# A change to a kernel

A Trainium2 kernel in raw Bass. Each change is traced through the code before it is run; then its result is given, and at the end why.

## The inputs

From the reference program:

~~~python
D_MODEL = 1024
BATCH = 1
SEQ = 1024
DEPTH = 1
DEC_BATCH = 8
DEC_SEQ = 8
PAST_LEN = 1024
PAGE_SIZE = 128
D_MIX = D_MODEL
H_DIFF = 4
QK_HEAD_DIM = D_MIX // 16
V_HEAD_DIM = 2 * QK_HEAD_DIM
DIFF_WIDTH = H_DIFF * V_HEAD_DIM
A_GROUPS = 4
A_WIDTH = D_MIX - DIFF_WIDTH
A_GROUP_DIM = A_WIDTH // A_GROUPS
CHUNK = 128
Q_COLS = H_DIFF * 2 * QK_HEAD_DIM
K_COLS = Q_COLS
V_COLS = DIFF_WIDTH
IN_COLS = Q_COLS + K_COLS + V_COLS + 2 * A_WIDTH
D_FF = 11 * D_MODEL // 4
CONV_W = 3
REL_BUCKETS = 32
REL_MAX_EXACT = REL_BUCKETS // 2
REL_MAX_DIST = 128
Q_BLOCK = 128
NORM_EPS = 1e-6
SUBLN_EPS = 1e-5
NEG_INF = -1e30
kernel_name = "hymba_diffattn_chunkmlp_convffn_step"
_drawn_inputs = setup_inputs
def setup_inputs(seed: int = 0) -> dict:
    key = jax.random.key(seed)
    ks = jax.random.split(key, 32)
    f = jnp.float32
    n_pages = PAST_LEN // PAGE_SIZE
    n_pool = (DEC_BATCH * n_pages * 5) // 4
    def nrm(k, shape, scale=1.0):
        return jax.random.normal(k, shape, f) * scale
    def gain(k, shape):
        return 1.0 + 0.05 * jax.random.normal(k, shape, f)
    page_table = jax.random.permutation(ks[5], n_pool)[:DEC_BATCH * n_pages]
    page_table = page_table.reshape(DEC_BATCH, n_pages).astype(jnp.int32)
    return {
        "x_prompt": nrm(ks[0], (BATCH, SEQ, D_MODEL)),
        "x_sample": nrm(ks[1], (DEC_BATCH, DEC_SEQ, D_MODEL)),
        "cache_k": nrm(ks[2], (DEPTH, n_pool, PAGE_SIZE, H_DIFF, 2 * QK_HEAD_DIM)),
        "cache_v": nrm(ks[3], (DEPTH, n_pool, PAGE_SIZE, H_DIFF, V_HEAD_DIM)),
        "state_conv": nrm(ks[4], (DEPTH, DEC_BATCH, CONV_W - 1, 2 * D_FF)),
        "page_table": page_table,
        "rel_bias": nrm(ks[6], (REL_BUCKETS, H_DIFF), 0.5),
        "norm_mix_pre": gain(ks[7], (DEPTH, D_MODEL)),
        "norm_mix_post": gain(ks[8], (DEPTH, D_MODEL)),
        "norm_ffn_pre": gain(ks[9], (DEPTH, D_MODEL)),
        "norm_ffn_post": gain(ks[10], (DEPTH, D_MODEL)),
        "w_in": nrm(ks[11], (DEPTH, D_MODEL, IN_COLS), D_MODEL ** -0.5),
        "lambda_q1": nrm(ks[12], (DEPTH, QK_HEAD_DIM), 0.1),
        "lambda_k1": nrm(ks[13], (DEPTH, QK_HEAD_DIM), 0.1),
        "lambda_q2": nrm(ks[14], (DEPTH, QK_HEAD_DIM), 0.1),
        "lambda_k2": nrm(ks[15], (DEPTH, QK_HEAD_DIM), 0.1),
        "subln_gain": gain(ks[16], (DEPTH, V_HEAD_DIM)),
        "sgu_ln_gain": gain(ks[17], (DEPTH, A_WIDTH)),
        "sgu_ln_bias": nrm(ks[18], (DEPTH, A_WIDTH), 0.02),
        "w_spatial": nrm(ks[19], (DEPTH, A_GROUPS, CHUNK, CHUNK), CHUNK ** -0.5),
        "b_spatial": 1.0 + nrm(ks[20], (DEPTH, A_GROUPS, CHUNK), 0.02),
        "w_out": nrm(ks[21], (DEPTH, D_MIX, D_MODEL), D_MIX ** -0.5),
        "w_up": nrm(ks[22], (DEPTH, D_MODEL, 2 * D_FF), D_MODEL ** -0.5),
        "conv_w": nrm(ks[23], (DEPTH, CONV_W, 2 * D_FF), CONV_W ** -0.5),
        "conv_b": nrm(ks[24], (DEPTH, 2 * D_FF), 0.02),
        "w_down": nrm(ks[25], (DEPTH, D_FF, D_MODEL), D_FF ** -0.5),
    }
def setup_inputs(seed=0):
    import zlib
    import numpy as np
    out = dict(_drawn_inputs(seed))
    spreads = {}
    factors = {'lambda_q2': 64.0,
     'sgu_ln_bias': 2.993,
     'b_spatial': 15.268,
     'conv_b': 3.468,
     'lambda_q1': 4.275,
     'subln_gain': 5.384}
    for name, (base, spread) in spreads.items():
        noise = np.random.default_rng([zlib.crc32(name.encode()), seed]).standard_normal(out[name].shape)
        drawn = base * np.exp(spread * noise) if base else spread * noise
        out[name] = __import__('jax').numpy.asarray(drawn.astype(out[name].dtype))
    for name, factor in factors.items():
        out[name] = (out[name] * factor).astype(out[name].dtype)
    return out
~~~

## The kernel

This version passes the check below. Parts that the changes do not touch are left out, as marked.

~~~python
import math
from contextlib import ExitStack
import numpy as np
import concourse.bass as bass
from concourse import mybir
ALU = mybir.AluOpType
ACT = mybir.ActivationFunctionType
AX = mybir.AxisListType
F32 = mybir.dt.float32
F32R = mybir.dt.float32r
I32 = mybir.dt.int32
P = 128
D = 1024
KD = D // P
SEQ = 1024
QB = SEQ // P
NB, DS = 8, 8
NS = NB * DS
NTOK = NS + SEQ
CW = 364
NPAD = 3 * CW
STEPS = SEQ // P + 1
H, DH, DV = 4, 64, 128
PAGE, NPAGE = 128, 8
FF = 2816
JF = FF // P
AW = 512
AG = 4
# ... lines 29 to 32 left out
BUCKETS, MAX_EXACT, MAX_DIST = 32, 16, 128
LINE = 3 * P - 1
# ... lines 35 to 72 left out
def _program(ctx, nc, x_prompt, x_sample, cache_k, cache_v, state_conv, page_table, rel_bias,
# ... lines 74 to 90 left out
    ACT_BYTES = KD * NPAD * 4
    act_hi = at("act_hi", 0, [P, KD, NPAD], F32R)
    act_lo = at("act_lo", ACT_BYTES, [P, KD, NPAD], F32R)
# ... lines 94 to 96 left out
    gain = keep.put("gain", [P, D])
    sub_gain = keep.put("sub_gain", [P, DV])
# ... lines 99 to 142 left out
    uT = proj.put("uT", [P, AG, NTOK])
# ... lines 144 to 154 left out
    ws_nat = norm.put("ws_nat", [P, AG, P])
    ws_bd = norm.put("ws_bd", [NS, AG, NS])
# ... lines 157 to 159 left out
    bs = gate.put("bs", [P, AG, P])
    bs_smp = gate.put("bs_smp", [P, AG, NB, DS])
    ln_g = gate.put("ln_g", [P, AW])
    ln_b = gate.put("ln_b", [P, AW])
# ... lines 164 to 166 left out
    rel_sb = early.put("rel_sb", [BUCKETS, H])
    rel_rep = early.put("rel_rep", [BUCKETS + 1, H, P])
    lines_sb = early.put("lines_sb", [BUCKETS + 1, LINE])
    line_out = early.put("line_out", [P, H, LINE])
    lam_in = early.put("lam_in", [P, 4, DH])
# ... lines 172 to 221 left out
    wu_raw = split_place.put("wu_raw", [P, 2, KD, P])
    st_nat = split_place.put("st_nat", [P, 6, P])
# ... lines 224 to 230 left out
    wu_hi = ffn.put("wu_hi", [P, 2, KD, P], F32R)
    wu_lo = ffn.put("wu_lo", [P, 2, KD, P], F32R)
# ... lines 233 to 247 left out
    def sem(name):
        return ctx.enter_context(nc.semaphore(name))
# ... lines 250 to 255 left out
    gain_loaded = sem("gain_loaded")
    const_ready = sem("const_ready")
    ssq_ready = sem("ssq_ready")
# ... lines 259 to 263 left out
    w_loaded = [sem(f"w_loaded{i}") for i in range(2)]
    w_hi_ready = sem("w_hi_ready")
    w_lo_ready = sem("w_lo_ready")
# ... lines 267 to 274 left out
    gate_loaded = sem("gate_loaded")
    krow_stored = [sem(f"krow_stored{i}") for i in range(2)]
# ... lines 277 to 282 stand in the diff
    gate_mul = sem("gate_mul")
    gate_hi_ready = sem("gate_hi_ready")
    gate_lo_ready = sem("gate_lo_ready")
    sgu_stored = sem("sgu_stored")
    setup_loaded = sem("setup_loaded")
# ... lines 288 to 316 left out
    GROUPS = [("va", 0), ("va", 1), ("u", 0), ("u", 1), ("k", 0), ("k", 1), ("q", 0), ("q", 1), ("v", 0), ("v", 1)]
# ... lines 318 to 321 left out
    for g, (kind, half) in enumerate(GROUPS):
# ... lines 323 to 399 left out
    st_loaded = sem("st_loaded")
# ... lines 401 to 408 left out
    wu_hi_ready = sem("wu_hi_ready")
    wu_lo_ready = sem("wu_lo_ready")
# ... lines 411 to 427 left out
    cs_stored = sem("cs_stored")
    fout_ready = sem("fout_ready")
    y_stored = sem("y_stored")
    OUT_BASE = 16 * len(GROUPS)
    UP_BASE = OUT_BASE
    NIT = JF // 2
# ... lines 434 to 440 left out
    def load_smp_bias(eng):
        eng.wait_ge(line_stored, 16)
        eng.wait_ge(sbias_zero, 1)
        for b2 in range(2):
            for h in range(H):
                for m in range(2):
                    r = 64 * b2 + 16 * h + 8 * m
                    base = h * P * LINE + P - 1
                    eng.dma_start(smp_bias[r:r + 8, 0:P], bass.AP(toeplitz, base, [[LINE - 1, 8], [1, P]])).then_inc(sbias_loaded, 16)
# ... lines 450 to 455 stand in the diff
        src = w_in[0, 512 * (p % 2):512 * (p % 2 + 1), c0:c0 + GC].rearrange("(k p) c -> p k c", p=P)
        sp.dma_start(w_raw[:, p % 2], src).then_inc(w_loaded[p % 2], 16)
    def act_split_w(act, g):
        for p in (2 * g, 2 * g + 1):
            act.wait_ge(w_loaded[p % 2], 16 * (p // 2 + 1))
            if g >= 2:
                act.wait_ge(job_ready, first_of[g - 1])
            nc.scalar.copy(w_hi[:, g % 2, 4 * (p % 2):4 * (p % 2) + 4, :], w_raw[:, p % 2]).then_inc(w_hi_ready, 1)
    def dve_split_w(dve, g):
        for p in (2 * g, 2 * g + 1):
            ks = slice(4 * (p % 2), 4 * (p % 2) + 4)
            dve.wait_ge(w_hi_ready, p + 1)
            nc.vector.tensor_tensor(w_lo[:, g % 2, ks, :], w_raw[:, p % 2], w_hi[:, g % 2, ks, :].bitcast(F32),
# ... lines 469 to 485 stand in the diff
        sp.dma_start(select_sb[:], select[:, :]).then_inc(sel_loaded, 16)
        sp.dma_start(gain_col, subln_gain.rearrange("a d -> d a")).then_inc(sel_loaded, 16)
# ... lines 488 to 492 left out
        v_jobs = [n for n, job in enumerate(jobs) if job[0] == "v"]
        for i, n in enumerate(v_jobs):
# ... lines 495 to 497 left out
                sp.dma_start(v_out[s], v_all[0:rows(s), s, :]).then_inc(rows_stored, 16)
# ... lines 499 to 505 stand in the diff
                if b >= 1:
# ... lines 507 to 520 left out
        for b in range(1, NB):
# ... lines 522 to 529 left out
        load_values(NB - 1)
        sp.wait_ge(sout_lo_ready, 1)
        sp.dma_start(gain[:], norm_mix_post[0:1, :].to_broadcast([P, D])).then_inc(gain_loaded, 16)
        sp.wait_ge(wo_lo_ready, KD)
        sp.dma_start(gain2[:], norm_ffn_pre[0:1, :].to_broadcast([P, D])).then_inc(gain_loaded, 16)
        for t in range(STEPS + 1):
# ... lines 536 to 539 left out
            if t >= 1:
                sp.wait_ge(xmid_ready, t)
# ... lines 542 to 550 stand in the diff
                for e in range(2):
                    sp.dma_start(wu_raw[:, e], w_up[0, :, FF * e:FF * e + P].rearrange("(k p) c -> p k c", p=P)).then_inc(w_loaded[e], 16)
# ... lines 553 to 555 left out
        sp.dma_start(gain[:], norm_ffn_post[0:1, :].to_broadcast([P, D])).then_inc(gain_loaded, 16)
        def load_ffn(i, first, last):
            for t in range(2 if first else 0, 4):
                sp.wait_ge(wu_lo_ready, 4 * i + t - 1)
                c0 = (t % 2) * FF + P * (t // 2) + 2 * P * i
                src = w_up[0, :, bass.ds(c0, P)].rearrange("(k p) c -> p k c", p=P)
                sp.dma_start(wu_raw[:, t % 2], src).then_inc(w_loaded[t % 2], 16)
            for e in range(2):
                if not first:
# ... lines 565 to 568 left out
        for t in range(STEPS + 1):
# ... lines 570 to 573 left out
            if t >= 1:
                sp.wait_ge(fout_ready, t)
                dst = y_prompt[0, P * (t - 1):P * t, :] if t < STEPS else y_sample.rearrange("b t d -> (b t) d")
# ... lines 577 to 603 stand in the diff
            if kind == "va":
                nc.scalar.activation(va[0:rows(c), c, GC * half:GC * half + GC], PS[0:rows(c), bank_of[n], 0:GC],
                                     ACT.Gelu_apprx_tanh).then_inc(act_took, 1)
            elif kind == "u":
# ... lines 608 to 610 left out
                nc.scalar.activation(uT[:, 2 * half + f, KEPT[c]], PS[:, bank_of[n], 0:w],
                                     ACT.Gelu_apprx_tanh).then_inc(act_took, 1)
            else:
                if c >= 2:
                    act.wait_ge(krow_stored[c % 2], 16 * (c // 2))
                nc.scalar.copy(k_rows[0:rows(c), c % 2, :], PS[0:rows(c), bank_of[n], :]).then_inc(act_took, 1)
                act.wait_ge(act_took, took[n][1])
                act.dma_start(k_out[c], k_rows[0:rows(c), c % 2, :]).then_inc(krow_stored[c % 2], 16)
        def xt_hi(s):
            for h in range(2):
# ... lines 621 to 626 stand in the diff
                act.wait_ge(ssq_ready, s)
            nc.scalar.activation(junk[0:rows(s), :], x_in[0:rows(s), s % 3, :], ACT.Square,
                                 accum_out=ssq[0:rows(s), s:s + 1]).then_inc(ssq_ready, 1)
            if s >= 1:
                xt_hi(s - 1)
            if s == 0:
# ... lines 633 to 638 stand in the diff
        xt_hi(STEPS - 1)
        act.wait_ge(ws_turned, 1)
        nc.scalar.copy(wsT[:], PS[:, 2, :].rearrange("p (g t) -> p g t", g=AG)).then_inc(ws_taken, 1)
        act.wait_ge(ws_turned, 2)
        nc.scalar.copy(wbT[:], PS[0:NS, 3, 0:AG * NS].rearrange("p (g t) -> p g t", g=AG)).then_inc(ws_taken, 1)
        for n in range(STEPS - 3, STEPS):
# ... lines 645 to 651 stand in the diff
                split = g + 1
                act_split_w(act, split)
            if kind in ON_ACT and n >= STEPS:
                take_job(n)
        act.wait_ge(bias_loaded, 16)
# ... lines 657 to 663 stand in the diff
            for t in range(turns(i)):
# ... lines 665 to 667 left out
                w = slice(512 * t, min(512 * (t + 1), P * (i % QB + 1)))
                bank = 4 + (turns_before(i) + t) % 2
                nc.scalar.copy(at_sb[:, i % 2, w], PS[:, bank, 0:w.stop - w.start]).then_inc(at_taken, 1)
# ... lines 671 to 678 left out
        def out_square(i):
# ... lines 680 to 682 left out
            nc.scalar.activation(scratch[:, 0:DV], PS[:, 6, 0:DV], ACT.Square, scale=precip[:, i % 4, 0:1],
                                 accum_out=o_ssq[:, i % 4:i % 4 + 1]).then_inc(osq_ready, 1)
        def out_hi(g):
            act.wait_ge(ot_ready, g + 1)
            c0 = NS + P * OB * (g % (QB // OB))
            nc.scalar.copy(act_hi[:, g * OB // QB, c0:c0 + P * OB], PS[:, 7, :]).then_inc(ot_hi_ready, 1)
        nc.scalar.copy(sq[:], qT[:, :, 0:NS]).then_inc(sqk_ready, 1)
        nc.scalar.copy(sk[:], kT[:, :, 0:NS]).then_inc(sqk_ready, 1)
        for i in range(NSTEP + 4):
# ... lines 692 to 695 left out
            if i < NSTEP:
# ... lines 697 to 702 stand in the diff
            u, p = n // 4, n % 4
# ... lines 704 to 707 left out
            nc.scalar.copy(kt[:, u % 2, :, P * p:P * p + P], src).then_inc(kt_ready[1], 1)
# ... lines 709 to 714 left out
        def smp_take(pr):
# ... lines 716 to 718 left out
            nc.scalar.copy(s_at[:], PS[:, 5, :].rearrange("p (n c) -> p n c", n=NPAGE)).then_inc(sat_taken, 1)
        def smp_take_own(pr):
            act.wait_ge(sat_ready, 2 * pr + 2)
            nc.scalar.copy(s_own[:], PS[0:NS, 5, 0:NS]).then_inc(sat_taken, 1)
        act.wait_ge(ot_lo_ready, NSTEP // OB)
        act.wait_ge(ot_ready, NSTEP // OB)
        for u in range(2 * NB + 1):
            if u < 2 * NB:
# ... lines 727 to 736 left out
        act.wait_ge(osel_ready, NB)
        nc.scalar.activation(s_sq[:], PS[:, 7, 0:H * NS], ACT.Square).then_inc(ssq_s_ready, 1)
        act.wait_ge(sout_ready, 1)
        nc.scalar.copy(act_hi[:, 0:H, 0:NS], s_out[:].rearrange("p (h c) -> p h c", h=H)).then_inc(sout_hi_ready, 1)
        act.wait_ge(wo_loaded, 16 * KD)
        for k in range(KD):
            nc.scalar.copy(wo_hi[:, k, :], wo_raw[:, k, :]).then_inc(wo_hi_ready, 1)
        act.wait_ge(wo_lo_ready, KD)
        def x2_hi(t):
            for h in range(2):
                act.wait_ge(xt_ready, 2 * STEPS + 2 * t + h + 1)
                src = PS[:, 4 + (2 * t + h) % 4, :].rearrange("p (k t) -> p k t", k=4)[:, :, 0:rows(t)]
                nc.scalar.copy(act_hi[:, 4 * h:4 * h + 4, cols(t)], src).then_inc(xt_hi_ready, 1)
        for t in range(STEPS + 1):
            if t < STEPS:
# ... lines 752 to 759 left out
                nc.scalar.activation(junk2[0:r, :], x_mid[0:r, t % 2, :], ACT.Square,
# ... lines 761 to 766 stand in the diff
                n = 4 * i + t + ahead
                act.wait_ge(w_loaded[(t + ahead) % 2], UP_BASE + 8 * (n - (t + ahead) % 2) + 16)
                if ahead == 2:
# ... lines 770 to 777 stand in the diff
            for t in range(4):
                e, half = t // 2, t % 2
                act.wait_ge(up_ready, 4 * i + t + 1)
                if not first or t >= 2:
                    act.wait_ge(tap_ready, 4 * i + t - 1)
                h = h_sb[half]
                nc.scalar.copy(h[:].rearrange("p (c t) -> p c t", c=3), PS[:, 3 * half:3 * half + 3, 0:CW]).then_inc(h_ready, 1)
                nc.scalar.copy(hsw[:, half, e, :, 2:], PS[:, 3 * half, 0:NS].rearrange("p (b q) -> p b q", b=NB)).then_inc(hs_ready, 1)
                if not first or t >= 2:
                    act.wait_ge(prod_ready if half == 0 else g_lo_ready, 2 * i + e)
                act.wait_ge(h_ready, 4 * i + t + 1)
                if half == 0 and (not first or t >= 2):
                    act.wait_ge(silu_ready, 2 * i + e)
                tap, bias = cwi[:, 2, half, e:e + 1], cwi[:, 3, half, e:e + 1]
                nc.scalar.activation(conv[:, half, :], h[:, 0:NTOK], ACT.Identity, bias=bias, scale=tap).then_inc(conv_ready, 1)
                if not (last and t >= 2):
                    split(t, 2)
# ... lines 795 to 797 left out
                else:
                    act.wait_ge(prod_ready, 2 * i + e + 1)
                    if not first:
                        act.wait_ge(down_ready, YJ * i)
                    nc.scalar.copy(g_hi[:, e, :], conv[:, 1, :]).then_inc(g_hi_ready, 1)
                    if t == 1:
                        for k in range(2):
                            act.wait_ge(wd_loaded[k], 16 * i + 16)
                            nc.scalar.copy(wd_hi[:, k, :], wd_raw[:, k, :]).then_inc(wd_hi_ready, 1)
        iterations(act, ffn_act)
        for t in range(STEPS):
# ... lines 809 to 812 left out
            nc.scalar.activation(conv[0:r, 0, 0:D], y_acc[0:r, t, :], ACT.Square, accum_out=ssq[0:r, t:t + 1]).then_inc(ssq_ready, 1)
    @block.gpsimd
    def _(pool):
        nc.gpsimd.memset(ident[:], 0.0).then_inc(const_ready, 1)
        pool.wait_ge(const_ready, 1)
        nc.gpsimd.affine_select(out=ident[:], in_=ident[:], compare_op=ALU.not_equal, fill=1.0, base=0,
                                pattern=[[-1, P]], channel_multiplier=1).then_inc(const_ready, 1)
        nc.gpsimd.memset(small[:], -0.5).then_inc(const_ready, 1)
        nc.gpsimd.memset(smp_bias[:], NEG).then_inc(sbias_zero, 1)
        nc.gpsimd.memset(ws_bd[:], 0.0).then_inc(bd_zero, 1)
        for a in (act_hi, act_lo):
            nc.gpsimd.memset(a[:, :, NTOK:].bitcast(F32), 0.0).then_inc(pad_zero, 1)
        pool.wait_ge(const_ready, 3)
        nc.gpsimd.tensor_copy(identr[:], ident[:]).then_inc(const_ready, 1)
# ... lines 827 to 830 left out
        for s in range(STEPS):
# ... lines 832 to 837 stand in the diff
            nc.gpsimd.affine_select(out=w[:], in_=w[:], compare_op=ALU.is_ge, fill=0.0, base=0,
                                    pattern=[[0, AG], [1, n]], channel_multiplier=-1).then_inc(ws_cut, 1)
        for s in range(STEPS):
# ... lines 841 to 844 left out
            nc.gpsimd.tensor_tensor(va[0:r, s, :], va[0:r, s, :], ln_g[0:r, :], ALU.mult).then_inc(pool_step, 1)
            own_step(pool, pool_step)
            nc.gpsimd.tensor_tensor(va[0:r, s, :], va[0:r, s, :], ln_b[0:r, :], ALU.add).then_inc(vn_ready, 1)
# ... lines 848 to 850 left out
        for i in range(NSTEP):
            c = slice(i % 4, i % 4 + 1)
            pool.wait_ge(osq_ready, i + 1)
            nc.gpsimd.tensor_scalar(o_mean[:, c], o_ssq[:, c], 1.0 / DV, SUBLN_EPS, ALU.mult, ALU.add).then_inc(pool_step, 1)
# ... lines 855 to 859 left out
        nc.gpsimd.tensor_tensor(s_rstd, s_mean, neg_half.to_broadcast([P, 2]), ALU.pow).then_inc(srstd_ready, 1)
        def root2(src, mean, dst, t, src_sem, n, done_sem):
            r, c = rows(t), slice(t, t + 1)
            pool.wait_ge(src_sem, n)
            nc.gpsimd.tensor_scalar(mean[0:r, c], src[0:r, c], 1.0 / D, EPS, ALU.mult, ALU.add).then_inc(pool_step, 1)
# ... lines 865 to 875 left out
        def ffn_pool(i, first, last):
# ... lines 877 to 881 left out
            for half in range(2):
                nc.gpsimd.tensor_copy(hsw[:, half, :, :, 0:2], stT[:, bass.ds(JF * half + 2 * i, 2)]).then_inc(hsp_ready, 1)
        def keep_states(i):
            for half in range(2):
                nc.gpsimd.tensor_copy(stT[:, bass.ds(JF * half + 2 * i, 2)], hsw[:, half, :, :, DS:]).then_inc(cs_kept, 1)
                nc.gpsimd.tensor_copy(cpT[:, bass.ds(JF * half + 2 * i, 2)], cpw[:, half]).then_inc(cs_kept, 1)
# ... lines 888 to 897 left out
        for t in range(STEPS):
# ... lines 899 to 901 left out
            nc.gpsimd.tensor_scalar(mean_sq[0:r, c], ssq[0:r, c], 1.0 / D, EPS, ALU.mult, ALU.add).then_inc(pool_step, 1)
# ... lines 903 to 908 left out
    def _(dve):
        dve.wait_ge(gain_loaded, 16)
        def bias_tables():
            nc.vector.memset(rel_rep[:], 1.0).then_inc(rep_ready, 1)
            dve.wait_ge(setup_loaded, 16 * 7)
            dve.wait_ge(rep_ready, 1)
            for h in range(H):
                nc.vector.tensor_copy(rel_rep[0:BUCKETS, h, :], rel_sb[:, h:h + 1].to_broadcast([BUCKETS, P])).then_inc(rep_ready, 1)
            nc.vector.tensor_tensor(lam_prod[:], lam_in[:, 0:2, :], lam_in[:, 2:4, :], ALU.mult).then_inc(lam_step, 1)
            nc.vector.tensor_scalar(sub_gain[:], sub_gain[:], 1.0 - LAM_INIT, None, ALU.mult).then_inc(lam_step, 1)
            dve.wait_ge(lam_step, 2)
            dve.wait_ge(const_ready, 3)
# ... lines 921 to 925 left out
        def xt_lo(s):
            for h in range(2):
                src = PS[:, (2 * s + h) % 4, :].rearrange("p (k t) -> p k t", k=4)[:, :, 0:rows(s)]
                dve.wait_ge(xt_hi_ready, 2 * s + h + 1)
                nc.vector.tensor_tensor(act_lo[:, 4 * h:4 * h + 4, cols(s)], src,
                                        act_hi[:, 4 * h:4 * h + 4, cols(s)].bitcast(F32),
                                        ALU.subtract).then_inc(xt_lo_ready, 1)
        for s in range(STEPS):
# ... lines 934 to 937 left out
            nc.vector.scalar_tensor_tensor(x_nrm[0:r, s % 2, :], x_in[0:r, s % 3, :], rstd[0:r, s:s + 1],
                                           gain[0:r, :], ALU.mult, ALU.mult).then_inc(nrm_ready, 1)
            if s >= 1:
                xt_lo(s - 1)
            if s == 0:
                bias_tables()
# ... lines 944 to 955 stand in the diff
            dve.wait_ge(act_took, STEPS + s + 1)
# ... lines 957 to 959 left out
        def center(s):
            r = rows(s)
            dve.wait_ge(ln_rstd_ready, s + 1)
            nc.vector.tensor_scalar(va[0:r, s, :], va[0:r, s, :], ln_mv[0:r, s, 0:1], ln_rstd[0:r, s:s + 1],
                                    ALU.subtract, ALU.mult).then_inc(vc_ready, 1)
        for n, (kind, g, half, f, c) in enumerate(jobs):
            if g > split - 1 and g + 1 < len(GROUPS) and g + 1 > split:
                split = g + 1
                dve_split_w(dve, split)
# ... lines 969 to 977 left out
            if kind in ("q", "k"):
                w = KEPT[c].stop - KEPT[c].start
                dst = (qT if kind == "q" else kT)[:, 2 * half + f, KEPT[c]]
                if kind == "q":
                    nc.vector.tensor_scalar(dst, PS[:, bank_of[n], 0:w], DH ** -0.5, None, ALU.mult).then_inc(dve_took, 1)
                else:
                    nc.vector.tensor_copy(dst, PS[:, bank_of[n], 0:w]).then_inc(dve_took, 1)
            elif kind == "gate":
                s, w = c, rows(c)
# ... lines 987 to 992 stand in the diff
                nc.vector.tensor_tensor(g_sum[:, s % 2, :, 0:w], ps, b_of, ALU.add).then_inc(dve_took, 1)
                dve.wait_ge(dve_took, took[n][1])
                nc.vector.tensor_tensor(uT[:, :, cols(s)], g_sum[:, s % 2, :, 0:w], uT[:, :, cols(s)],
                                        ALU.mult).then_inc(gate_mul, 1)
            else:
                r = rows(c)
                vh = slice(GC * half, GC * half + GC)
                if c == 0 and half == 1:
                    dve.wait_ge(bias_hi_ready, 1)
                    nc.vector.tensor_tensor(bias_lo[:], bias_raw[:], bias_hi[:].bitcast(F32),
                                            ALU.subtract).then_inc(bias_lo_ready, 1)
# ... lines 1004 to 1006 left out
                nc.vector.tensor_copy(v_all[0:r, c, vh], PS[0:r, bank_of[n], 0:GC]).then_inc(dve_took, 1)
# ... lines 1008 to 1016 stand in the diff
            nc.vector.tensor_reduce(nmax[:, i % 4, m:m + 1], src, AX.X, ALU.max, negate=True).then_inc(nmax_ready, 1)
# ... lines 1018 to 1029 left out
        def out_norm(i):
# ... lines 1031 to 1033 left out
            nc.vector.scalar_tensor_tensor(o_nrm[:, i % QB, :], PS[:, 6, 0:DV], o_fac[:, i % 4:i % 4 + 1], sub_gain[:],
                                           ALU.mult, ALU.mult).then_inc(onrm_ready, 1)
        def out_lo(g):
            dve.wait_ge(ot_hi_ready, g + 1)
            c0 = NS + P * OB * (g % (QB // OB))
            dst = slice(c0, c0 + P * OB)
            nc.vector.tensor_tensor(act_lo[:, g * OB // QB, dst], PS[:, 7, :], act_hi[:, g * OB // QB, dst].bitcast(F32),
                                    ALU.subtract).then_inc(ot_lo_ready, 1)
        dve.wait_ge(lam_ready, 1)
        for i in range(NSTEP + 4):
            if 0 <= i - 1 < NSTEP:
                mix(i - 1)
            if i < NSTEP:
                row_max(i, 0)
# ... lines 1048 to 1053 stand in the diff
        nc.vector.scalar_tensor_tensor(row_coef, select_sb[:, 65:66], neg_lam, select_sb[:, 64:65], ALU.mult, ALU.add).then_inc(rowcoef_step, 1)
        nc.vector.tensor_scalar(gain_col, gain_col, 1.0 - LAM_INIT, None, ALU.mult).then_inc(rowcoef_step, 1)
# ... lines 1056 to 1066 left out
        def take_rows(b):
# ... lines 1068 to 1070 left out
            nc.vector.tensor_copy(o_rows[:], PS[0:DS * H, 6, :]).then_inc(orows_ready, 1)
        def q_pad(pr):
            if pr >= 1:
                dve.wait_ge(sscore_ready, 4 * pr)
            for m in range(2):
                d = slice(DH * m, DH * m + DH)
                dst = qp[d, :].rearrange("p (b h c) -> p b h c", b=2, h=H)[:, :, :, DS * m:DS * m + DS]
# ... lines 1078 to 1118 left out
        dve.wait_ge(sat_ready, NB)
        nc.vector.tensor_scalar(s_mean, PS[:, 6, 0:2], 1.0 / DV, SUBLN_EPS, ALU.mult, ALU.add).then_inc(smean_ready, 1)
# ... lines 1121 to 1128 left out
        nc.vector.tensor_tensor(act_lo[:, 0:H, 0:NS], s_out[:].rearrange("p (h c) -> p h c", h=H),
                                act_hi[:, 0:H, 0:NS].bitcast(F32), ALU.subtract).then_inc(sout_lo_ready, 1)
        for k in range(KD):
            dve.wait_ge(wo_hi_ready, k + 1)
            nc.vector.tensor_tensor(wo_lo[:, k, :], wo_raw[:, k, :], wo_hi[:, k, :].bitcast(F32), ALU.subtract).then_inc(wo_lo_ready, 1)
        dve.wait_ge(gain_loaded, 48)
        def x2_lo(t):
            for h in range(2):
# ... lines 1137 to 1139 left out
                nc.vector.tensor_tensor(act_lo[:, 4 * h:4 * h + 4, dst], src, act_hi[:, 4 * h:4 * h + 4, dst].bitcast(F32),
                                        ALU.subtract).then_inc(xt_lo_ready, 1)
        for t in range(STEPS + 1):
            if t < STEPS:
                r, j = rows(t), 2 * (t % 2)
                dve.wait_ge(yrstd_ready, t + 1)
                nc.vector.scalar_tensor_tensor(y_nrm[0:r, t % 2, :], PS[0:r, j:j + 2, :].rearrange("p a b -> p (a b)"),
                                               rstd2[0:r, t:t + 1], gain[0:r, :], ALU.mult, ALU.mult).then_inc(ynrm_ready, 1)
# ... lines 1148 to 1155 left out
                    dve.wait_ge(xt_ready, 2 * STEPS + 2 * (t - 1))
                nc.vector.scalar_tensor_tensor(x2_nrm[0:r, t % 2, :], x_mid[0:r, t % 2, :], rstd3[0:r, t:t + 1], gain2[0:r, :],
# ... lines 1158 to 1163 stand in the diff
            n = min(32, 2 * JF - 32 * b)
            nc.vector.tensor_copy(stT[:, 32 * b:32 * b + n], PS[:, 4 + b, 0:16 * n].rearrange("p (j b r) -> p j b r", b=NB, r=2)).then_inc(st_taken, 1)
        dve.wait_ge(cw_turned, 1)
        nc.vector.tensor_copy(cw[:], PS[:, 3, 0:8 * JF].rearrange("p (w a j) -> p w a j", w=4, a=2)).then_inc(cw_taken, 1)
# ... lines 1168 to 1173 left out
        def ffn_dve(i, first, last):
            adds = iter(range(0 if first else YJ))
# ... lines 1176 to 1179 left out
            def split(t, ahead):
# ... lines 1181 to 1189 stand in the diff
                h = h_sb[half]
# ... lines 1191 to 1193 left out
                nc.vector.scalar_tensor_tensor(conv[:, half, NS + 1:], h[:, NS:NTOK - 1], w1, conv[:, half, NS + 1:],
                                               ALU.mult, ALU.add).then_inc(tap1_ready, 1)
                some_adds(t, 2)
                nc.vector.tensor_copy(cpw[:, half, e, :], h[:, NTOK - 2:NTOK]).then_inc(tap1_ready, 1)
                dve.wait_ge(hs_ready, u + 1)
                smp_c = conv[:, half, 0:NS].rearrange("p (b q) -> p b q", b=NB)
                nc.vector.scalar_tensor_tensor(smp_c, hsw[:, half, e, :, 1:DS + 1], w1, smp_c, ALU.mult, ALU.add).then_inc(tap1_ready, 1)
                dve.wait_ge(tap1_ready, 3 * u + 3)
                nc.vector.scalar_tensor_tensor(smp_c, hsw[:, half, e, :, 0:DS], w0, smp_c, ALU.mult, ALU.add).then_inc(stap_ready, 1)
                some_adds(t, 1)
                dve.wait_ge(stap_ready, u + 1)
                nc.vector.scalar_tensor_tensor(conv[:, half, NS + 2:], h[:, NS:NTOK - 2], w0, conv[:, half, NS + 2:],
                                               ALU.mult, ALU.add).then_inc(tap_ready, 1)
                some_adds(t, 2)
                if not (last and t >= 2):
                    split(t, 2)
                some_adds(t, 2)
                if half == 1:
# ... lines 1212 to 1216 left out
                    nc.vector.tensor_tensor(g_lo[:, e, :], conv[:, 1, :], g_hi[:, e, :].bitcast(F32), ALU.subtract).then_inc(g_lo_ready, 1)
                    if t == 1:
                        for k in range(2):
                            dve.wait_ge(wd_hi_ready, 2 * i + k + 1)
                            nc.vector.tensor_tensor(wd_lo[:, k, :], wd_raw[:, k, :], wd_hi[:, k, :].bitcast(F32), ALU.subtract).then_inc(wd_lo_ready, 1)
# ... lines 1222 to 1226 left out
        dve.wait_ge(gain_loaded, 64)
# ... lines 1228 to 1232 left out
        def take_states(q):
            dve.wait_ge(st_turned, 2 + 7)
            if q < 6:
                n = min(8, 2 * JF - 8 * q)
                nc.vector.tensor_copy(st_nat[0:16 * n, q, :], PS[0:16 * n, q, 0:P]).then_inc(st_taken, 1)
            else:
                nc.vector.tensor_copy(cw_nat[:, 0:2, :], PS[0:2 * JF, 0, P:3 * P].rearrange("p (r c) -> p r c", r=2)).then_inc(st_taken, 1)
# ... lines 1240 to 1248 left out
    def _(pe):
        pe.wait_ge(const_ready, 4)
        def bias_lines():
            for h in range(H):
                pe.wait_ge(rep_ready, h + 2)
                nc.tensor.matmul(PS[:, 4 + h, 0:LINE], rel_rep[:, h, :], lines_sb[:], start=True, stop=True).then_inc(line_ready, 1)
        def project(n):
            kind, g, half, f, c = jobs[n]
            if n == first_of[g]:
                pe.wait_ge(w_lo_ready, 2 * g + 2)
# ... lines 1259 to 1274 left out
            else:
                if kind in ("va", "v"):
                    out, stat, mov = PS[:, bank_of[n], 0:GC], wide(c), slice(0, GC)
                    pairs = [(a[:, k, stat], w[:, g % 2, k, :]) for k in range(KD)
                             for a, w in ((act_hi, w_hi), (act_hi, w_lo), (act_lo, w_hi))]
                else:
                    out = PS[:, bank_of[n], 0:CW]
                    pairs = [(w[:, g % 2, k, P * f:P * f + P], a[:, k, CHUNKS[c]]) for k in range(KD)
                             for w, a in ((w_hi, act_hi), (w_hi, act_lo), (w_lo, act_hi))]
                for i, (lhs, rhs) in enumerate(pairs):
# ... lines 1285 to 1287 left out
        for s in range(STEPS):
# ... lines 1289 to 1301 left out
                pe.wait_ge(line_taken, H)
# ... lines 1303 to 1309 stand in the diff
                mm = nc.tensor.transpose(PS[0:n, 2 + i, n * g:n * g + n], w[:, g, :], ident[0:n, 0:n])
# ... lines 1311 to 1319 left out
        def scores(i, m):
# ... lines 1321 to 1326 left out
            d = slice(DH * m, DH * m + DH)
            qs = slice(NS + P * (n - 1), NS + P * n)
# ... lines 1329 to 1479 left out
        for t in range(STEPS):
# ... lines 1481 to 1484 left out
            for half in range(2):
                parts = [(a, w, k) for k in range(KD) for a, w in ((act_hi, wo_hi), (act_hi, wo_lo), (act_lo, wo_hi))]
                for j, (a, w, k) in enumerate(parts):
# ... lines 1488 to 1493 left out
                turn_x2(t - 2)
# ... lines 1495 to 1501 stand in the diff
            if q in (3, 5):
                mm.then_inc(st_turned, 1)
        pe.wait_ge(cw_loaded, 16 * 4)
        for w in range(4):
            mm = nc.tensor.transpose(PS[:, 3, 2 * JF * w:2 * JF * (w + 1)], cw_nat[:, w, :], ident[0:2 * JF, 0:2 * JF])
        mm.then_inc(cw_turned, 1)
        def ffn_pe(i, first, last):
            for t in range(4):
                half = t % 2
                if t == 2 and not first:
                    down_share(i - 1)
                if first and t == 1:
                    pe.wait_ge(st_taken, 2)
                    pe.wait_ge(cw_taken, 1)
                pe.wait_ge(wu_lo_ready, 4 * i + t + 1)
                if not first or t >= 2:
                    pe.wait_ge(h_ready, 4 * i + t - 1)
                    pe.wait_ge(hs_ready, 4 * i + t - 1)
                for c in range(3):
                    parts = [(a, b, k) for k in range(KD) for a, b in ((wu_hi, act_hi), (wu_hi, act_lo), (wu_lo, act_hi))]
                    for j, (a, b, k) in enumerate(parts):
# ... lines 1523 to 1569 left out
~~~

## The check

Each version is built for the chip and then run in the instruction-level simulator with its race detector on. The run must end, and the outputs must be finite and agree with the reference within bounds. A version can fail by a data race, a semaphore race, a deadlock, NaN or inf, wrong values, a read of memory that it has not written, or a refusal by the build. The simulator fills memory that was never written with NaN and refuses most reads of bytes that still belong to an earlier tile. The race detector takes semaphore waits and drains, with what follows from them, as order. Queue order serves between TensorE's matmuls and transposes, except in the row-tile case below; on another engine it does not order a compute instruction's write after an earlier compute instruction's read, whatever the distance. It also counts as data races, when nothing orders them, two engines on one PSUM bank and 32-partition quadrant, reads included; two matmuls from different row tiles of one tiling mode into one bank and quadrant; and two Pool instructions in which different Q7 cores both read or both write the same 16 partitions, the cores being counted from each operand's start partition. A wait on an engine's compute instruction covers its earlier compute instructions. Most reads of SBUF or PSUM bytes last written under another tensor's name are refused, padding included.

## Change 1, to the kernel above

~~~diff
--- before.py
+++ after.py
@@ -277,6 +277,7 @@
     v_kept = sem("v_kept")
     bd_zero = sem("bd_zero")
     pad_zero = sem("pad_zero")
+    bs_ready = sem("bs_ready")
     ws_turned = sem("ws_turned")
     ws_taken = sem("ws_taken")
     ws_cut = sem("ws_cut")
@@ -450,6 +451,8 @@
                     c = P + DS * (6 + b2)
                     eng.dma_start(smp_bias[r:r + 8, c:c + DS],
                                   bass.AP(toeplitz, base + P, [[LINE - 1, 8], [1, DS]])).then_inc(sbias_loaded, 16)
+    def state_rows(states, q, n):
+        return states[0].rearrange("b r (j c) -> j (b r) c", c=P)[8 * q:8 * q + n]
     def load_w(sp, p):
         kind, half = GROUPS[p // 2]
         c0 = W_COL[kind] + GC * half
@@ -469,17 +472,34 @@
                                     ALU.subtract).then_inc(w_lo_ready, 1)
     @block.sync
     def _(sp):
-        sp.dma_start(rel_sb[:], rel_bias[:, :]).then_inc(setup_loaded, 16)
-        sp.dma_start(lines_sb[:], lines[:, :]).then_inc(setup_loaded, 16)
-        sp.dma_start(gain[:], norm_mix_pre[0:1, :].to_broadcast([P, D])).then_inc(gain_loaded, 16)
         for s in range(STEPS):
             if s >= 3:
                 sp.wait_ge(nrm_ready, s - 2)
             sp.dma_start(x_in[0:rows(s), s % 3, :], x_tiles[s]).then_inc(x_loaded[s % 3], 16)
+            if s == 0:
+                sp.dma_start(gain[:], norm_mix_pre[0:1, :].to_broadcast([P, D])).then_inc(gain_loaded, 16)
             if s == 2:
                 for p in range(2):
                     load_w(sp, p)
-        for p in range(2, 2 * len(GROUPS)):
+                sp.dma_start(rel_sb[:], rel_bias[:, :]).then_inc(setup_loaded, 16)
+                sp.dma_start(lines_sb[:], lines[:, :]).then_inc(setup_loaded, 16)
+                for i, lam in enumerate((lambda_q1, lambda_q2, lambda_k1, lambda_k2)):
+                    sp.dma_start(lam_in[:, i, :], lam[0:1, :].to_broadcast([P, DH])).then_inc(setup_loaded, 16)
+                sp.dma_start(sub_gain[:], subln_gain[0:1, :].to_broadcast([P, DV])).then_inc(setup_loaded, 16)
+            if s == 4:
+                for p in range(2, 4):
+                    sp.wait_ge(w_lo_ready, p - 1)
+                    load_w(sp, p)
+            if s == 5:
+                sp.dma_start(ws_nat[:], w_spatial[0].rearrange("g t s -> t g s")).then_inc(gate_loaded, 16)
+                sp.wait_ge(bd_zero, 1)
+                for b in range(NB):
+                    o = slice(DS * b, DS * (b + 1))
+                    sp.dma_start(ws_bd[o, :, o], w_spatial[0, :, 0:DS, 0:DS].rearrange("g t s -> t g s")).then_inc(gate_loaded, 16)
+                sp.dma_start(bs[:], b_spatial[0:1].to_broadcast([P, AG, P])).then_inc(gate_loaded, 16)
+                sp.dma_start(ln_g[:], sgu_ln_gain[0:1, :].to_broadcast([P, AW])).then_inc(gate_loaded, 16)
+                sp.dma_start(ln_b[:], sgu_ln_bias[0:1, :].to_broadcast([P, AW])).then_inc(gate_loaded, 16)
+        for p in range(4, 2 * len(GROUPS)):
             sp.wait_ge(w_lo_ready, p - 1)
             load_w(sp, p)
         load_smp_bias(sp)
@@ -499,7 +519,7 @@
         sp.wait_ge(dve_took, n_dve)
         sp.dma_start(pages[:], page_table.rearrange("b n -> (b n)").rearrange("(a n) -> a n", a=1)).then_inc(page_loaded, 16)
         sp.wait_ge(page_loaded, 16)
-        sp.wait_ge(gate_lo_ready, 1)
+        sp.wait_ge(gate_lo_ready, AG)
         n_pool = cache_k.shape[1]
         def load_keys(b):
             for p in range(NPAGE):
@@ -542,9 +562,8 @@
                 sp.dma_start(mid_dram[t - 1, 0:rows(t - 1), :], x_mid[0:rows(t - 1), (t - 1) % 2, :]).then_inc(xmid_stored[(t - 1) % 2], 16)
             if t == 0:
                 for q in range(6):
-                    for j in range(8 * q, min(8 * q + 8, 2 * JF)):
-                        sp.dma_start(st_nat[16 * (j % 8):16 * (j % 8) + 16, q, :],
-                                     state_conv[0].rearrange("b r c -> (b r) c")[:, P * j:P * j + P]).then_inc(st_loaded, 16)
+                    n = min(8, 2 * JF - 8 * q)
+                    sp.dma_start(st_nat[0:16 * n, q, :], state_rows(state_conv, q, n)).then_inc(st_loaded, 16)
                 for w in range(3):
                     sp.dma_start(cw_nat[:, w, :], conv_w[0, w].rearrange("(j c) -> j c", c=P)).then_inc(cw_loaded, 16)
                 sp.dma_start(cw_nat[:, 3, :], conv_b[0].rearrange("(j c) -> j c", c=P)).then_inc(cw_loaded, 16)
@@ -577,27 +596,14 @@
                 sp.dma_start(dst, y_acc[0:rows(t - 1), t - 1, :]).then_inc(y_stored, 16)
         for q in range(6):
             sp.wait_ge(st_taken, 2 + q + 1)
-            for j in range(8 * q, min(8 * q + 8, 2 * JF)):
-                sp.dma_start(conv_sample[0].rearrange("b r c -> (b r) c")[:, P * j:P * j + P],
-                             st_nat[16 * (j % 8):16 * (j % 8) + 16, q, :]).then_inc(cs_stored, 16)
+            n = min(8, 2 * JF - 8 * q)
+            sp.dma_start(state_rows(conv_sample, q, n), st_nat[0:16 * n, q, :]).then_inc(cs_stored, 16)
         sp.wait_ge(st_taken, 2 + 7)
         sp.dma_start(conv_prompt[0, 0].rearrange("r (j c) -> j r c", c=P), cw_nat[:, 0:2, :]).then_inc(cs_stored, 16)
-        sp.wait_ge(cs_stored, 16 * (2 * JF + 1))
+        sp.wait_ge(cs_stored, 16 * (6 + 1))
         sp.wait_ge(y_stored, 16 * STEPS)
     @block.scalar
     def _(act):
-        for i, lam in enumerate((lambda_q1, lambda_q2, lambda_k1, lambda_k2)):
-            act.dma_start(lam_in[:, i, :], lam[0:1, :].to_broadcast([P, DH])).then_inc(setup_loaded, 16)
-        act.dma_start(sub_gain[:], subln_gain[0:1, :].to_broadcast([P, DV])).then_inc(setup_loaded, 16)
-        act.dma_start(ws_nat[:], w_spatial[0].rearrange("g t s -> t g s")).then_inc(gate_loaded, 16)
-        act.dma_start(bs[:], b_spatial[0:1].to_broadcast([P, AG, P])).then_inc(gate_loaded, 16)
-        act.dma_start(ln_g[:], sgu_ln_gain[0:1, :].to_broadcast([P, AW])).then_inc(gate_loaded, 16)
-        act.dma_start(ln_b[:], sgu_ln_bias[0:1, :].to_broadcast([P, AW])).then_inc(gate_loaded, 16)
-        act.wait_ge(bd_zero, 1)
-        for b in range(NB):
-            o = slice(DS * b, DS * (b + 1))
-            act.dma_start(ws_bd[o, :, o], w_spatial[0, :, 0:DS, 0:DS].rearrange("g t s -> t g s")).then_inc(gate_loaded, 16)
-            act.dma_start(bs_smp[:, :, b, :], b_spatial[0:1, :, 0:DS].to_broadcast([P, AG, DS])).then_inc(gate_loaded, 16)
         def take_job(n):
             kind, g, half, f, c = jobs[n]
             act.wait_ge(job_ready, n + 1)
@@ -621,6 +627,7 @@
                 act.wait_ge(xt_ready, 2 * s + h + 1)
                 src = PS[:, (2 * s + h) % 4, :].rearrange("p (k t) -> p k t", k=4)[:, :, 0:rows(s)]
                 nc.scalar.copy(act_hi[:, 4 * h:4 * h + 4, cols(s)], src).then_inc(xt_hi_ready, 1)
+        act.wait_ge(const_ready, 3)
         for s in range(STEPS):
             act.wait_ge(x_loaded[s % 3], 16 * (s // 3 + 1))
             if s >= 1:
@@ -633,6 +640,8 @@
                 act_split_w(act, 0)
             if s >= 3:
                 take_job(s - 3)
+            if s == 7:
+                act_split_w(act, 1)
             if s == 4:
                 act.wait_ge(line_taken, H)
                 act.dma_start(bass.AP(toeplitz, 0, [[LINE, P], [P * LINE, H], [1, LINE]]), line_out[:]).then_inc(line_stored, 16)
@@ -645,7 +654,6 @@
             take_job(n)
         act.wait_ge(lam_step, 3)
         nc.scalar.activation(lam_exp, lam_sum, ACT.Exp).then_inc(lam_exp_ready, 1)
-        act_split_w(act, 1)
         split = 1
         for n, (kind, g, half, f, c) in enumerate(jobs):
             if g > split - 1 and g + 1 < len(GROUPS) and g + 1 > split:
@@ -657,7 +665,8 @@
         nc.scalar.copy(bias_hi[:], bias_raw[:]).then_inc(bias_hi_ready, 1)
         act.wait_ge(dve_took, n_dve)
         act.wait_ge(gate_mul, STEPS)
-        nc.scalar.copy(act_hi[:, 4:8, 0:NTOK], uT[:]).then_inc(gate_hi_ready, 1)
+        def gated_hi(g):
+            nc.scalar.copy(act_hi[:, 4 + g, 0:NTOK], uT[:, g, :]).then_inc(gate_hi_ready, 1)
         for i in range(2):
             act.wait_ge(krow_stored[i], 16 * ((STEPS + 1 - i) // 2))
         def take_turned(i):
@@ -697,6 +706,8 @@
                 exponent(i, 1)
             if 0 <= i - 1 < NSTEP:
                 take_turned(i - 1)
+            if i < AG:
+                gated_hi(i)
             if i >= OB + 3 and (i - OB - 3) % OB == 0:
                 out_hi((i - OB - 3) // OB)
         def take_keys(n):
@@ -761,6 +772,9 @@
                                      accum_out=ssq3[0:r, t:t + 1]).then_inc(ssq_ready, 1)
             if t >= 2:
                 x2_hi(t - 2)
+        for half in range(2):
+            act.wait_ge(w_loaded[half], UP_BASE + 16)
+            nc.scalar.copy(wu_hi[:, half], wu_raw[:, half]).then_inc(wu_hi_ready, 1)
         x2_hi(STEPS - 1)
         def ffn_act(i, first, last):
             def split(t, ahead):
@@ -770,8 +784,6 @@
                     act.wait_ge(up_ready, 4 * i + t + 1)
                 nc.scalar.copy(wu_hi[:, (t + ahead) % 2], wu_raw[:, (t + ahead) % 2]).then_inc(wu_hi_ready, 1)
             if first:
-                split(0, 0)
-                split(1, 0)
                 act.wait_ge(yacc_zero, 1)
             act.wait_ge(cwi_ready, i + 1)
             act.wait_ge(hsp_ready, 2 * i + 2)
@@ -832,6 +844,9 @@
             r = rows(s)
             pool.wait_ge(ssq_ready, s + 1)
             root(ssq[0:r, s:s + 1], rstd[0:r, s:s + 1], s, r, 1.0 / D, EPS, rstd_ready)
+        pool.wait_ge(gate_loaded, 16 * (4 + NB))
+        for b in range(NB):
+            nc.gpsimd.tensor_copy(bs_smp[:, :, b, :], bs[:, :, 0:DS]).then_inc(bs_ready, 1)
         for i, w in enumerate((wsT, wbT)):
             pool.wait_ge(ws_taken, i + 1)
             n = P if i == 0 else NS
@@ -944,12 +959,13 @@
                 dve_split_w(dve, 0)
             if s == 1:
                 take_lines()
+            if s == 8:
+                dve_split_w(dve, 1)
         xt_lo(STEPS - 1)
         dve.wait_ge(lam_exp_ready, 1)
         nc.vector.tensor_scalar(lam_dif, lam_exp[:, 1:2], LAM_INIT, None, ALU.subtract).then_inc(lam_step, 1)
         dve.wait_ge(lam_step, 4)
         nc.vector.tensor_tensor(neg_lam, lam_dif, lam_exp[:, 0:1], ALU.subtract).then_inc(lam_ready, 1)
-        dve_split_w(dve, 1)
         split = 1
         def layer_stats(s):
             r = rows(s)
@@ -987,6 +1003,8 @@
                 b_of = bs[:] if s < STEPS - 1 else bs_smp[:].rearrange("p g b t -> p g (b t)")
                 if s == 0:
                     dve.wait_ge(act_took, n_u_done)
+                    dve.wait_ge(gate_loaded, 16 * (4 + NB))
+                    dve.wait_ge(bs_ready, NB)
                 if s >= 2:
                     dve.wait_ge(gate_mul, s - 1)
                 ps = PS[:, bank_of[n], :].rearrange("p (g t) -> p g t", g=AG)[:, :, 0:w]
@@ -1008,9 +1026,10 @@
                 if c == STEPS - 1:
                     dve.wait_ge(dve_took, took[n][1])
                     nc.vector.tensor_copy(v_smp[0:NS, vh], v_all[0:NS, c, vh]).then_inc(v_kept, 1)
-        dve.wait_ge(gate_hi_ready, 1)
-        nc.vector.tensor_tensor(act_lo[:, 4:8, 0:NTOK], uT[:], act_hi[:, 4:8, 0:NTOK].bitcast(F32),
-                                ALU.subtract).then_inc(gate_lo_ready, 1)
+        def gated_lo(g):
+            dve.wait_ge(gate_hi_ready, g + 1)
+            nc.vector.tensor_tensor(act_lo[:, 4 + g, 0:NTOK], uT[:, g, :], act_hi[:, 4 + g, 0:NTOK].bitcast(F32),
+                                    ALU.subtract).then_inc(gate_lo_ready, 1)
         def row_max(i, m):
             dve.wait_ge(score_ready, 2 * i + m + 1)
             src = PS[:, 2 * m:2 * m + 2, :].rearrange("p a b -> p (a b)")[:, 0:P * (i % QB + 1)]
@@ -1048,6 +1067,8 @@
                 row_max(i, 1)
             if 0 <= i - 2 < NSTEP:
                 out_norm(i - 2)
+            if 1 <= i <= AG:
+                gated_lo(i - 1)
             if i >= OB + 3 and (i - OB - 3) % OB == 0:
                 out_lo((i - OB - 3) // OB)
         dve.wait_ge(sel_loaded, 32)
@@ -1158,6 +1179,9 @@
                                                ALU.mult, ALU.mult).then_inc(nrm_ready, 1)
             if t >= 2:
                 x2_lo(t - 2)
+        for half in range(2):
+            dve.wait_ge(wu_hi_ready, half + 1)
+            nc.vector.tensor_tensor(wu_lo[:, half], wu_raw[:, half], wu_hi[:, half].bitcast(F32), ALU.subtract).then_inc(wu_lo_ready, 1)
         x2_lo(STEPS - 1)
         for b in range(2):
             dve.wait_ge(st_turned, b + 1)
@@ -1181,9 +1205,6 @@
                 dve.wait_ge(wu_hi_ready, 4 * i + t + ahead + 1)
                 q = (t + ahead) % 2
                 nc.vector.tensor_tensor(wu_lo[:, q], wu_raw[:, q], wu_hi[:, q].bitcast(F32), ALU.subtract).then_inc(wu_lo_ready, 1)
-            if first:
-                split(0, 0)
-                split(1, 0)
             for t in range(4):
                 e, half = t // 2, t % 2
                 u = 4 * i + t
@@ -1303,7 +1324,7 @@
             if s >= 1:
                 pe.wait_ge(xt_lo_ready, 2 * s)
                 project(s - 1)
-        pe.wait_ge(gate_loaded, 16 * (4 + 2 * NB))
+        pe.wait_ge(gate_loaded, 16 * (4 + NB))
         pe.wait_ge(xt_lo_ready, 2 * STEPS - 2)
         for i, (w, n) in enumerate(((ws_nat, P), (ws_bd, NS))):
             for g in range(AG):
@@ -1495,7 +1516,7 @@
         turn_x2(STEPS - 2)
         turn_x2(STEPS - 1)
         pe.wait_ge(xt_lo_ready, 2 * STEPS + 2 * STEPS)
-        pe.wait_ge(st_loaded, 16 * 2 * JF)
+        pe.wait_ge(st_loaded, 16 * 6)
         for q in range(6):
             n = min(8, 2 * JF - 8 * q)
             mm = nc.tensor.transpose(PS[:, 4 + q // 4, P * (q % 4):P * (q % 4) + 16 * n], st_nat[0:16 * n, q, :], ident[0:16 * n, 0:16 * n])
~~~

### Trace

1. The hunks, in the diff's order.
   - `bs_ready` is a new semaphore. `state_rows` is a DRAM view [n, 16, 128] of a state tensor.
   - SP: `gain` follows `x_in` 0. The `setup_loaded` loads move to s==2, pieces 2 and 3 of w to s==4, the `gate_loaded` loads to s==5.
   - SP: the `gate_lo_ready` wait becomes AG. State loads and stores become 6 each, and the `cs_stored` wait becomes 16*7.
   - ACT: its opening DMAs and `bd_zero` wait go, and `const_ready` 3 is waited. `act_split_w(1)` moves to s==7. The gate copy becomes four `gated_hi`. Two wu splits move ahead of `x2_hi(STEPS - 1)`.
   - Pool: eight copies `bs` to `bs_smp`.
   - DVE: `dve_split_w(1)` moves to s==8, waits on `gate_loaded` and `bs_ready` appear, four `gated_lo` replace one subtract, and two wu splits move earlier.
   - PE: the waits become `gate_loaded` 16*12 and `st_loaded` 16*6.

2. Setup counts. `rel_sb`, `lines_sb`, four lambdas and `sub_gain` are 7 DMAs, and DVE waits `setup_loaded, 16 * 7`. Does DVE at s==0 block SP? SP reaches s==2 with no wait. At s=3 it needs `nrm_ready` 1, which DVE issues before `bias_tables()`. No cycle.

3. Gate counts. `ws_nat`, `bs`, `ln_g`, `ln_b` and 8 `ws_bd` blocks make 12 DMAs, or 192. PE, Pool and DVE all wait 16*(4+8)=192, so no partial count is trusted. SP waits `bd_zero` 1 before the `ws_bd` blocks, so the memset precedes them. Pool raises `bd_zero` before its root loop, and SP at s=5 needs only `nrm_ready` 3. The loads end.

4. `bs_smp`. Pool waits 192, then copies `bs[:, :, 0:DS]` into `[:, :, b, :]` for b=0..7, covering all 64 columns on 128 partitions. Both operands are F32 in SBUF and start at partition 0, so each Q7 core keeps its own partitions. DVE waits `bs_ready` 8 before the gate jobs. At s=8 it reads the same values that the old DMAs brought. Written and ordered.

5. Early w pieces. SP at s==4 waits `w_lo_ready` 1, then 2, from `dve_split_w(0)` at DVE s==0, and reloads `w_raw` slots 0 and 1. `w_loaded` reaches 32 each; `act_split_w(1)` waits 16*(2//2+1)=32. The later loop starts at p=4 and waits 3, so no piece is repeated. Per parity 10 loads give 160 = `UP_BASE`.

6. Can ACT s==7 and DVE s==8 lock? `take_job(4)` on ACT at s=7 needs PE `project(4)`, which needs `xt_lo_ready` 10, from DVE s=5. Then `w_hi_ready` becomes 4, ACT goes on to s=8, and DVE at s=8 needs 3 and 4. Its `xt_lo(7)` precedes that and needs ACT's `xt_hi(7)` at s=8, which follows the split on ACT. No ring.

7. The old split of group 1 followed `lam_step` 3. If `w_hi` slot 1 shared bytes with early tiles, is that order lost? ACT at s==4 waits `line_taken` H. DVE takes lines at s==1, after the lambda work at s==0, so that order remains. The placement of w against `x_in` and `x_nrm` is in left-out lines.

8. Removed ACT wait. `bd_zero` 1 covered Pool's earlier constants, since a wait on an engine's compute instruction covers its earlier compute instructions. The new `const_ready` 3 covers `ident` and `small`. ACT reads no `ws_bd` directly; PE takes its order through the DMAs.

9. Gate split. Before the loop ACT waits `dve_took` n_dve and `gate_mul` STEPS=9, then `gated_hi(g)` writes `act_hi[:, 4 + g, 0:NTOK]` at i=0..3. DVE at i=1 waits `gate_hi_ready` 1, at i=4 waits 4. All projection reads of these slices ended before `dve_took` was complete. DVE's read of `uT` is ordered through ACT's `gate_mul` wait. The 2-D slices have equal shape [128, 1088].

10. Does DVE at i=1 block ACT at i=0? ACT at i=0 needs `row_max` (0,0) and (0,1), both at DVE i=0. At i=4 DVE needs ACT's i=3, whose `take_turned(2)` rests on `mix(2)` at DVE i=3. The chain always goes backward.

11. `uT` now lives to i=4. SP's key and page loads wait `gate_lo_ready` AG=4, so memory reused by them is guarded. Whether an attention buffer shares `uT` bytes is in left-out placement lines; nothing printed shows it.

12. State DMAs. `"b r (j c) -> j (b r) c"`: the step of b is 2*5632 and that of r is 5632, so (b r) merges to 16 steps of 5632. The walk j, (b r), c meets partition 16*(j%8)+(b r), as the old loop did. For q=5, n=44-40=4, giving 64 rows. The sides are [16n, 128] and [n, 16, 128] with equal element counts. The SBUF side takes partitions from dim 0 with a plain row step. The skill states no equal-rank rule for DMA operands. Counts: 6 loads against 16*6; 6+1 stores against 16*7.

13. wu splits. The old wait for n=0 and n=1 was `UP_BASE`+16; the new one is the same. Each of `wu_hi_ready` and `wu_lo_ready` reaches 2 as before, so `load_ffn` waits and later `4 * i` counts hold. SP loads `wu_raw` at t==0, ahead of need. ACT issues both copies before `x2_hi(STEPS - 1)`, and DVE's waits 1 and 2 precede `x2_lo(STEPS - 1)`: no cycle.

14. Does the earlier `wu_hi` write hit something live? ACT has passed `x2_hi(STEPS - 2)`, whose `xt_ready` comes from PE's `turn_x2(STEPS - 2)`, issued after the last output matmul. The Trainium skill's TensorE page states that matmuls complete in program order, so `wo_hi` and `wo_lo` reads are done. Only `x2_nrm` slot 0 is still to be read by `turn_x2(STEPS - 1)`. Whether `wu_hi` or `wu_lo` lies over it is in left-out lines.

15. Weighing. Every printed count and wait agrees. The riskiest new access is the `wu_hi`/`wu_lo` write before the last transpose; for the output weights it is closed by `x2_hi(t - 2)`, and for `x2_nrm` only placement decides. Next come the longer life of `uT` and the DMA of unequal rank. No fault follows from a printed line, so the forecast is a pass, with those reserves.

Verdict before the run: it passes the check (chance of passing: 71 in 100).

### Result

The version passed the check.

## Why change 1 passed

A near version failed with a data race:

~~~text
RaceCondition: Single-core race (core 0)
WRITE(small_55) without proper synchronization with prior op WRITE(small_55) which is Pool instruction #8, but this WRITE is only synchronized with Pool instructions through #4.
Prior Instruction I-3497 :  PL Memset out=[dt.float32@small_55_set:[[256, 128], [1, 256]]] mode=Const constant=3204448256  update:S[const_ready]++1
Current Instruction I-2325 : ACT Activation wait:S[x_loaded0]>=16 out=[dt.float32@junk_72_set:[[1024, 128], [1, 1024]], dt.float32@small_55_set+16:[[256, 128], [1, 1]]] in=[dt.float32@x_in_70_set:[[3072, 128], [1, 1024]], 0, 1, 0] func=ActivationFunctionType.Square  update:S[ssq_ready]++1
~~~

From that version to this one:

~~~diff
--- before.py
+++ after.py
@@ -628,4 +628,5 @@
                 src = PS[:, (2 * s + h) % 4, :].rearrange("p (k t) -> p k t", k=4)[:, :, 0:rows(s)]
                 nc.scalar.copy(act_hi[:, 4 * h:4 * h + 4, cols(s)], src).then_inc(xt_hi_ready, 1)
+        act.wait_ge(const_ready, 3)
         for s in range(STEPS):
             act.wait_ge(x_loaded[s % 3], 16 * (s // 3 + 1))
~~~

The easiest break is the removal of ACT's opening `act.wait_ge(bd_zero, 1)`. It stood before the `ws_bd` DMAs, but it also ordered ACT after `nc.gpsimd.memset(small[:], -0.5)`: Pool issues that memset earlier than the `ws_bd` memset, and by the check's rule a wait on an engine's compute instruction covers its earlier compute instructions.

With the DMAs moved to SP, ACT's first compute is the Square whose `accum_out=ssq[0:rows(s), s:s + 1]` lies inside `small`. The near version left it waiting only on `x_loaded0`. Its message names exactly this pair: the Pool Memset with constant 3204448256, which is -0.5, updating `const_ready`, and the ACT Activation writing `small_55_set+16`.

The version that passed differs by one line, `act.wait_ge(const_ready, 3)`. Pool's first increment is the `ident` memset, the second is `affine_select` after `pool.wait_ge(const_ready, 1)`, and the third is the `small` memset. The fourth comes only after Pool waits for 3. So the count 3 includes the `small` memset, and ACT's Square follows it.

The trace in hindsight. The forecast was right. Step 8 decided it: it saw that the `bd_zero` wait had covered Pool's constants and that `const_ready` 3 covers `small`. It named no ACT write into `small`, though, and step 15 ranked the `wu_hi`/`wu_lo` write as riskiest instead.

Step 3 is false in "SP at s=5 needs only `nrm_ready` 3": SP has also passed `w_lo_ready` 1 and 2 at s==4. Those come from DVE at s==0, so the loads still end.

Steps 7, 11 and 14 rested on left-out placement lines. The pass settles those overlaps, and the unequal-rank DMA of step 12, for the build and simulator. A chip run of them is not run.

To carry over. When DMAs and their wait move off an engine, list what that wait ordered by coverage of the producer's earlier instructions, and check that engine's first writes, `accum_out` columns included, against a memset of the same tensor.
